# A change to a kernel

A Trainium2 kernel in raw Bass. Each change is traced through the code before it is run; then its result is given, and at the end why.

## The inputs

From the reference program:

~~~python
D_MODEL = 2048
BATCH = 1
SEQ = 256
DEPTH = 1
CHUNK = 64
D_MIX = D_MODEL
D_A = D_MIX // 2
D_B = D_MIX - D_A
GROUP_DIM = 64
N_GROUPS_A = D_A // GROUP_DIM
N_GROUPS_B = D_B // GROUP_DIM
CONV_A_WIDTH = 3
CONV_B_WIDTH = 31
D_IN = 3 * D_A + 2 * D_B
D_FF = 4 * D_MODEL
EPS = 1e-6
DEPTH_2 = 2
N_A_LAYERS = DEPTH_2 // 2
N_B_LAYERS = DEPTH_2 - N_A_LAYERS
RMS_EPS = 1e-6
E_A = D_MODEL
POOL_WINDOWS = (2, 4, 8, 16)
N_POOL_GROUPS = len(POOL_WINDOWS)
POOL_GROUP_DIM = E_A // N_POOL_GROUPS
HEAD_DIM = 128
HEADS_PER_GROUP = D_MODEL // HEAD_DIM
DILATED_PAIRS = ((128, 1), (512, 4), (2048, 16))
N_DIL_GROUPS = len(DILATED_PAIRS)
E_B = HEADS_PER_GROUP * HEAD_DIM
ROPE_THETA = 10000.0
NEG_INF = -1e30
_drawn_inputs = setup_inputs
def setup_inputs(seed=0):
    out = dict(first_inputs(seed))
    for name, value in second_inputs(seed + 1).items():
        if name != "x":
            out[name + "_2"] = value
    return out
def setup_inputs(seed=0):
    import zlib
    import numpy as np
    out = dict(_drawn_inputs(seed))
    spreads = {}
    factors = {'conv_b_bias': 2.733,
     'ln_b_gain': 5.51,
     'ln_b_bias': 6.906,
     'mix_post_gain': 3.548,
     'mlp_pre_gain': 4.074,
     'mlp_post_gain': 4.588,
     'norm_kv_2': 4.753,
     'norm_b_2': 4.571}
    for name, (base, spread) in spreads.items():
        noise = np.random.default_rng([zlib.crc32(name.encode()), seed]).standard_normal(out[name].shape)
        drawn = base * np.exp(spread * noise) if base else spread * noise
        out[name] = __import__('jax').numpy.asarray(drawn.astype(out[name].dtype))
    for name, factor in factors.items():
        out[name] = (out[name] * factor).astype(out[name].dtype)
    return out
~~~

## The kernel

This version passes the check below. Parts that the changes do not touch are left out, as marked.

~~~python
from contextlib import ExitStack
import numpy as np
import concourse.bass as bass
from concourse import mybir
from concourse.alu_op_type import AluOpType as ALU
F32 = mybir.dt.float32
F32R = mybir.dt.float32r
ACT = mybir.ActivationFunctionType
AX_X = mybir.AxisListType.X
P = 128
TOKENS = 256
HALVES = TOKENS // P
D = 2048
KT = D // P
D_A = D // 2
TILES_A = D_A // P
D_FF = 4 * D
# ... lines 18 to 20 left out
ROOT = D ** -0.5
HEADS = D // P
# ... lines 23 to 29 left out
BANK = 512
UNIT = 1024
RAW_SLOTS = 4
SPLIT_SLOTS = 8
NARROW = 256
WIDE = 512
SUPER = 1024
SUPERS = D_FF // SUPER
# ... lines 38 to 44 stand in the diff
CONV_OPS = 3 * TAPS_OUT
CONV_UNITS = 16
TAP_SLOTS = 4
ROW_CONV_B = 0
ROW_CONV_A = ROW_CONV_B + CONV_B
ROW_BIAS_B = ROW_CONV_A + CONV_A
ROW_LN_GAIN = ROW_BIAS_B + 1
ROW_LN_BIAS = ROW_LN_GAIN + 1
ROW_SCALE = ROW_LN_BIAS + 1
ROWS = ROW_SCALE + 2
class Signal:
    def __init__(self, sem):
        self.sem = sem
        self.count = 0
        self.values = {}
        self.counted = False
    def inc(self, *events, by=1):
        self.count += by
        for event in events:
            self.values[event] = self.count
        return self.sem, by
    def at(self, event):
        return self.sem, self.values[event] if self.counted else 1
# ... lines 68 to 72 left out
class Aside:
    def __init__(self):
        self.left = []
    def add(self, steps):
        self.left.append(steps)
    def begin(self, steps):
        next(steps)
        self.left.append(steps)
    def step(self):
        while self.left:
            try:
                next(self.left[0])
                return
            except StopIteration:
                self.left.pop(0)
    def finish(self):
        while self.left:
            self.step()
def run_all(steps):
    for _ in steps:
        pass
# ... lines 94 to 104 left out
        self.count = len(self.units)
        self.direct = False
        self.id = self.at = self.last = self.pair = self.bank = self.before = self.freed = None
def build(nc, t, out):
    ctx = ExitStack()
    with ctx:
        def sb(name, shape, dt=F32):
            return ctx.enter_context(nc.sbuf_tensor(name, shape, dt))
        signals = []
        def signal(name):
            signals.append(Signal(ctx.enter_context(nc.semaphore(name))))
            return signals[-1]
# ... lines 117 to 121 left out
        resid = sb("resid", [P, HALVES, D])
        wide_rows = sb("wide_rows", [P, HALVES, D])
        ident = sb("ident", [P, P])
        early = sb("early_tables", [P, TILES_A * ROWS + P])
        feature = early[:, 0:TILES_A * ROWS].rearrange("p (a b) -> p a b", a=TILES_A)
        mean_ones = early[:, TILES_A * ROWS:]
# ... lines 128 to 133 left out
        sumsq = sb("sumsq", [P, HALVES, 8])
        rstd = sb("rstd", [P, HALVES])
# ... lines 136 to 138 left out
        value = sb("value", [P, 2, BANK])
        banks = ctx.enter_context(nc.psum_tensor("job_banks", [P, 4, BANK], F32))
        aux = ctx.enter_context(nc.psum_tensor("aux_banks", [P, 4, BANK], F32))
        raw_ready = [signal(f"raw_ready{i}") for i in range(RAW_SLOTS)]
# ... lines 143 to 145 left out
        x_ready = [signal(f"x_ready{i}") for i in range(HALVES)]
# ... lines 147 to 151 left out
        rows_turned = signal("rows_turned")
# ... lines 153 to 155 left out
        weights_turned = signal("weights_turned")
        attended = signal("attended")
        high_done = signal("high_done")
        x_high = signal("x_high")
        part_copied = signal("part_copied")
        squared = signal("squared")
        kept = signal("kept")
# ... lines 163 to 168 stand in the diff
        centred_squared = signal("centred_squared")
        deviation = signal("deviation")
        exped = signal("exped")
        weighed = signal("weighed")
        pt_copied = signal("pt_copied")
        low_done = signal("low_done")
        x_low = signal("x_low")
        gathered = signal("gathered")
        taken = signal("taken")
        consts_made = signal("consts_made")
        mean_square = signal("mean_square")
        row_scaled = signal("row_scaled")
# ... lines 181 to 192 left out
        rstd_made = signal("rstd_made")
# ... lines 194 to 202 left out
        mix_b = [j for i in range(pairs) for j in (parts_in[4][i], parts_in[3][i])]
        mix_a = [j for i in range(pairs) for j in (parts_in[1][i], parts_in[2][i], parts_in[0][i])]
        begun = [Job(w_out, 0, TILES_A, c * WIDE, True) for c in range(EARLY)]
# ... lines 206 to 233 left out
        for job in mix_b[2:] + mix_a + group_jobs:
# ... lines 235 to 237 left out
        turns = 0
        for n, job in enumerate(order):
# ... lines 240 to 257 left out
        for job in ended + proj:
            job.freed = [(squared, (job.id, half)) for half in (0, 1)]
        for job in down[0] + vals:
# ... lines 261 to 268 left out
        for i, job in enumerate(group_jobs):
# ... lines 270 to 282 left out
        conv = wide_rows[:, 0, :].rearrange("p (j n) -> p j n", j=TILES_A)
        squares = wide_rows[:, 1, :].rearrange("p (j n) -> p j n", j=TILES_A)
# ... lines 285 to 290 left out
        silu_gate = wide_rows[:, :, :].rearrange("p h (j n) -> p (h j) n", n=TOKENS)
        key_t = resid[:, :, :].rearrange("p h (j n) -> p (h j) n", n=TOKENS)
# ... lines 293 to 296 left out
        mid = P // 2
        cos = rope[:, 0, :].unsqueeze(1).to_broadcast([P, 2, TOKENS])
        sin = rope[:, 1, :].unsqueeze(1).to_broadcast([P, 2, TOKENS])
        resid_dram = t["residual"].rearrange("(h p) n -> p h n", p=P)
        out_v = out.rearrange("b (h p) n -> p (b h) n", p=P)
        def scores_of(half):
            flat = aux[:, half:half + 2, :].rearrange("p a n -> p (a n)")[:, 0:(half + 1) * GROUPS * P]
            return flat.rearrange("p (g n) -> p g n", g=GROUPS)
# ... lines 305 to 310 stand in the diff
            return banks[:, bank, :] if bank < 4 else aux[:, bank - 2, :]
        def pair_of(job):
            return banks[:, 2 * job.pair:2 * job.pair + 2, :]
        def of_job(job):
            if job.direct:
                return bank_at(job.bank).rearrange("p (f n) -> p f n", f=2)
            return value_of(job)
        def there(e, job):
# ... lines 319 to 321 left out
        def value_of(job):
            return value[:, job.pair, :].rearrange("p (f n) -> p f n", f=2)
        def parts_of_x(buf, kts, halves):
            toks = slice(halves[0] * P, (halves[-1] + 1) * P)
            return bufs[buf][:, kts, 0, toks], bufs[buf][:, kts, 1, toks]
        BOTH = (0, 1)
        def four(c):
            return slice(4 * c, 4 * c + 4)
# ... lines 330 to 342 left out
        def sync(e):
            issued = 0
            def loads(upto):
                nonlocal issued
                while issued <= min(upto, total - 1):
                    n, slot = issued, issued % RAW_SLOTS
                    src, k = units[n]
                    dst = raw[:, slot, :].rearrange("p (k n) -> p k n", k=k)
                    if n >= RAW_SLOTS:
                        e.wait_ge(*low_done.at(n - RAW_SLOTS))
                    e.dma_start(dst, src).then_inc(*raw_ready[slot].inc(n, by=16))
                    issued += 1
            def through(job):
                loads(job.last + SPLIT_SLOTS + RAW_SLOTS - 1)
            def load_row(i, name, src):
# ... lines 358 to 367 stand in the diff
                     (staging[ROW_LN_GAIN:ROW_LN_GAIN + 1, :], t["ln_b_gain"]),
                     (staging[ROW_LN_BIAS:ROW_LN_BIAS + 1, :], t["ln_b_bias"]),
                     (staging[ROW_SCALE:ROW_SCALE + 2, :], t["scale_a_2"][0].rearrange("(a n) -> a n", a=2))]
            for dst, src in small:
                e.dma_start(dst, src).then_inc(*vectors_ready.inc("vectors", by=16))
            loads(SPLIT_SLOTS + RAW_SLOTS - 2)
            through(begun[-1])
            e.wait_ge(*x_low.at(("y_a", pairs - 1)))
            e.wait_ge(*x_low.at(("y_b", pairs - 1)))
            load_row(0, "mix_post", t["mix_post_gain"][0])
            load_row(1, "mlp_pre", t["mlp_pre_gain"][0])
# ... lines 379 to 381 left out
            load_row(0, "mlp_post", t["mlp_post_gain"][0])
            e.wait_ge(*row_scaled.at(("up", 1, 3)))
            load_row(1, "norm_a", t["norm_a_2"][0])
            through(up[1][-1])
            for dst, src in ((rope[:, :, :], t["c_rope"]), (masks[:, :, :], t["c_masks"]),
                             (counts[:, :, :], t["c_counts"])):
                e.dma_start(dst, src).then_inc(*const_ready.inc("consts", by=16))
            through(grp[-1][-1])
            e.wait_ge(*x_low.at(("pooled", N_POOL - 1)))
# ... lines 391 to 393 left out
            for i in range(HALVES):
                e.wait_ge(*squared.at(("x_a", len(proj_a) - 1, i)))
                e.dma_start(resid_dram[:, i, :], resid[:, i, :]).then_inc(*spilled[i].inc("x", by=16))
# ... lines 397 to 401 left out
            e.dma_start(resid[:, :, :], resid_dram).then_inc(*reloaded.inc("x", by=16))
            through(proj_b[-1])
            for half in range(HALVES):
                for c in (2, 0, 3, 1):
                    cols = PIECES[c]
                    e.wait_ge(*(finished if c < 2 else row_scaled).at(("final", half, c)))
                    e.dma_start(out_v[:, half, cols], wide_rows[:, half, cols]).then_inc(*stored.inc("out", by=16))
            e.wait_ge(*stored.at("out"))
        def tensor(e):
            aside = Aside()
            seen = set()
            def x_there(event):
                if event is not None and event not in seen:
                    seen.add(event)
                    e.wait_ge(*x_low.at(event))
# ... lines 417 to 421 left out
            def direct_unit(job, buf, first, u, comes):
# ... lines 423 to 430 left out
                for k in range(job.per_unit):
# ... lines 432 to 435 left out
                    for f in range(2):
                        cols = slice(f * P, (f + 1) * P)
                        e.matmul(o[:, f, :], wh[:, k, cols], xh, start=kt == 0 and f == 0, stop=False)
                        e.matmul(o[:, f, :], wh[:, k, cols], xl, start=False, stop=False)
                        made = e.matmul(o[:, f, :], wl[:, k, cols], xh, start=False,
                                        stop=kt == job.tiles - 1 and f == 1)
                made.then_inc(*unit_used.inc(n))
            def narrow_unit(job, buf, first, u, halves, low_halves, comes):
                n = job.at + u
                s = n % SPLIT_SLOTS
                wh = high[:, s, :].rearrange("p (k n) -> p k n", n=NARROW)
                wl = low[:, s, :].rearrange("p (k n) -> p k n", n=NARROW)
                x = bufs[buf]
                toks = slice(halves[0] * P, (halves[-1] + 1) * P)
                low_toks = slice(low_halves[0] * P, (low_halves[-1] + 1) * P) if low_halves else None
                e.wait_ge(*(low_done.at(n) if low_halves else high_done.at(n)))
                for k in range(job.per_unit):
                    kt = u * job.per_unit + k
                    for h in sorted(set(halves) | set(low_halves)):
                        x_there(comes(first + kt, h))
                    opens = kt == 0 and halves[0] == 0
                    for f in range(2):
                        bank = 2 * job.pair + f
                        if opens:
                            bank_free(job, f)
                        o = banks[:, bank, :].rearrange("p (a n) -> p a n", a=2)
                        if len(halves) == 2:
                            o_both, rhs = banks[:, bank, :], x[:, first + kt, :, :].rearrange("p a n -> p (a n)")
                        else:
                            o_both, rhs = o[:, :, toks], x[:, first + kt, :, toks]
                        made = e.matmul(o_both, wh[:, k, f * P:(f + 1) * P], rhs, start=opens, stop=False)
                    for f in range(2 if low_halves else 0):
                        o = banks[:, 2 * job.pair + f, :].rearrange("p (a n) -> p a n", a=2)
                        made = e.matmul(o[:, 0, low_toks], wl[:, k, f * P:(f + 1) * P], x[:, first + kt, 0, low_toks],
                                        start=False, stop=kt == job.tiles - 1)
                if halves[-1] == 1:
                    made.then_inc(*unit_used.inc(n))
            def narrow(job, buf, comes, first=0):
                for u in range(job.count):
                    if job.direct:
                        direct_unit(job, buf, first, u, comes)
# ... lines 477 to 507 stand in the diff
                soon, last = BEGUN[name]
                first_pass(two, "a", by_four(name), soon)
                next(turns)
                first_pass(two, "a", by_four(name), last)
                run_all(turns)
                second_pass(two, "a", by_four(name), soon + last)
            def wide_unit(job, buf, first, u, half, opens, closes, comes):
                n = job.at + u
                s = n % SPLIT_SLOTS
                wh = high[:, s, :].rearrange("p (k n) -> p k n", n=WIDE)
                wl = low[:, s, :].rearrange("p (k n) -> p k n", n=WIDE)
                o, x = bank_at(2 * job.pair + half), bufs[buf]
                toks = slice(half * P, (half + 1) * P)
# ... lines 521 to 524 left out
                for k in range(job.per_unit):
                    kt = u * job.per_unit + k
                    x_there(comes(first + kt, half))
# ... lines 528 to 530 left out
                    made = e.matmul(o, xl, wh[:, k, :], start=False, stop=closes and kt == job.tiles - 1)
                return made
            def wide(job, buf, comes, first=0, opens=True, closes=True):
                for u in range(job.count):
                    made = wide_unit(job, buf, first, u, 0, opens, closes, comes)
                    if u == job.count - 1:
                        made.then_inc(*unit_used.inc(("half", job.id)))
                    made = wide_unit(job, buf, first, u, 1, opens, closes, comes)
                    made.then_inc(*unit_used.inc(job.at + u))
                    aside.step()
            def wide_by_half(jobs, buf, comes, first, after_first):
                for half in range(HALVES):
                    for job in jobs:
                        for u in range(job.count):
                            made = wide_unit(job, buf, first, u, half, True, True, comes)
                            if half == 1:
                                made.then_inc(*unit_used.inc(job.at + u))
                                aside.step()
                            elif u == job.count - 1:
                                made.then_inc(*unit_used.inc(("half", job.id)))
                    if half == 0:
                        aside.begin(after_first())
            def turned(name, half, pause, each=1, before=None):
                for _ in range(pause):
                    yield
                n = wide_rows[:, half, :]
                for c in range(len(PIECES)):
                    e.wait_ge(*row_scaled.at((name, half, c)))
                    if before is not None:
                        x_there((*before, c))
                    for i in range(WIDE // P):
                        k = c * (WIDE // P) + i
                        made = e.transpose(aux[:, c, i * P:(i + 1) * P], n[:, k * P:(k + 1) * P], ident[:, :])
                    made.then_inc(*rows_turned.inc((name, half, c)))
                    if pause and (c + 1) % each == 0:
# ... lines 566 to 572 stand in the diff
                x_there(("mix", 1, 3))
                for j in range(TILES_A):
                    made = e.transpose(aux[:, 3, j * ROWS:(j + 1) * ROWS], staging[:, j * P:(j + 1) * P],
                                       ident[0:ROWS, 0:ROWS])
                made.then_inc(*features_turned.inc("features"))
            def mean_of(name, src, bank):
                e.wait_ge(*layer_normed.at(("summed", name)))
                e.matmul(aux[:, bank, 0:TOKENS], mean_ones[:, :], src, start=True, stop=True).then_inc(
                    *averaged.inc(name))
            def layer_norm():
                for _ in range(4):
                    yield
                e.wait_ge(*consts_made.at("ones"))
                mean_of("mean", squares[:, TILES_A - 1, :], 0)
                for _ in range(4):
                    yield
                mean_of("square", squares[:, 0, :], 1)
                yield
# ... lines 591 to 598 stand in the diff
                narrow(mix_b[2 * i + 1], "a", by_four("mix"))
                aside.add(convolve_pauses())
            aside.add(layer_norm())
            for job in mix_a:
                narrow(job, "a", by_four("mix"))
            def mixed_comes(k, h):
                return ("y_a", k // 2) if k < TILES_A else ("y_b", (k - TILES_A) // 2)
            for job in begun:
                if job.pair == 2:
                    x_there(("mix", 1, 2))
                    e.wait_ge(*features_made.at("features"))
                wide(job, "b", mixed_comes, 0, True, False)
            aside.finish()
            for job in ended:
                wide(job, "b", mixed_comes, TILES_A, False, True)
            def add_normed(name, half, pause):
                yield from turned(name, half, pause, 2)
# ... lines 616 to 663 left out
            def attend(head):
# ... lines 665 to 669 left out
                for half in range(HALVES):
# ... lines 671 to 677 left out
                    for g in range(GROUPS):
                        made = e.matmul(scores_of(half)[:, g, :], q[:, g, half * P:(half + 1) * P],
                                        key_t[:, head, 0:(half + 1) * P], start=True, stop=True)
                    made.then_inc(*scored.inc((head, half)))
# ... lines 682 to 686 left out
                for blk in range(3):
                    own = weights_of(min(blk, 1))[:, 0, max(blk - 1, 0) * P:max(blk, 1) * P]
                    made = e.transpose(aux[:, 3, blk * P:(blk + 1) * P], own, ident[:, :])
                made.then_inc(*weights_turned.inc(head))
                for _ in range(1 if head < HEADS - 4 else 2):
                    yield
                cols = slice(head * P, (head + 1) * P)
# ... lines 694 to 697 left out
                made = e.matmul(aux[:, 3, P:2 * P], wide_rows[:, 1, cols], pt_buf[:, 2 * P:3 * P],
                                start=False, stop=True)
                made.then_inc(*attended.inc(head))
# ... lines 701 to 723 left out
        def scalar(e):
# ... lines 725 to 727 left out
            def highs(upto):
                nonlocal highs_made
                while highs_made <= min(upto, total - 1):
                    n, r, s = highs_made, highs_made % RAW_SLOTS, highs_made % SPLIT_SLOTS
                    e.wait_ge(*raw_ready[r].at(n))
                    if n >= SPLIT_SLOTS:
                        e.wait_ge(*unit_used.at(n - SPLIT_SLOTS))
                    e.activation(high[:, s, :], raw[:, r, :], ACT.Copy).then_inc(*high_done.inc(n))
                    highs_made += 1
# ... lines 737 to 746 left out
            def part(job):
                e.wait_ge(*unit_used.at(job.last))
                part_there(job.pair)
                e.activation(part_of(job), pair_of(job)[:, :, TOKENS:2 * TOKENS], ACT.Copy).then_inc(
                    *part_copied.inc(job.id))
                part_free[job.pair] = (gathered, (job.id, 0))
            def squares_of(event, half, c, src, junk):
                e.activation(junk, src, ACT.Square, scale=ROOT, accum_out=sumsq[:, half, c:c + 1]).then_inc(*squared.inc(*event))
            def split(event, buf, kts, halves, src, scale=1.0):
                e.activation(parts_of_x(buf, kts, halves)[0], src, ACT.Copy, scale=scale).then_inc(*x_high.inc(event))
            def turned(name, half, buf, pause, each=1, free=None):
                for _ in range(pause):
                    yield
                for c in range(len(PIECES)):
                    e.wait_ge(*rows_turned.at((name, half, c)))
                    if free is not None and c == 0:
                        e.wait_ge(*unit_used.at(free))
                    split((name, half, c), buf, four(c), (half,), aux[:, c, :].rearrange("p (k n) -> p k n", n=P))
                    if pause and (c + 1) % each == 0:
                        yield
# ... lines 767 to 772 stand in the diff
            def squares_of_x(half, pieces):
# ... lines 774 to 787 stand in the diff
                e.wait_ge(*layer_normed.at(("centred", 1)))
                e.activation(squares, conv, ACT.Square).then_inc(*centred_squared.inc("all"))
                yield
                yield
                yield
                yield
                e.wait_ge(*averaged.at("square"))
                e.activation(inv, aux[:, 1, 0:TOKENS], ACT.Sqrt, bias=eps[:, 0:1]).then_inc(*deviation.inc("sqrt"))
                yield
                def split_normed(i):
                    two = slice(2 * i, 2 * i + 2)
                    e.wait_ge(*product.at(("y_b", i)))
                    split(("y_b", i), "b", slice(TILES_A + 2 * i, TILES_A + 2 * i + 2), BOTH, squares[:, two, :], 0.5)
                for i in range(pairs):
                    two = slice(2 * i, 2 * i + 2)
                    e.wait_ge(*layer_normed.at(("scaled", i)))
                    for j in (2 * i, 2 * i + 1):
                        e.activation(conv[:, j, :], conv[:, j, :], ACT.Identity, scale=column(ROW_LN_GAIN, j),
                                     bias=column(ROW_LN_BIAS, j)).then_inc(*normed.inc(j))
                    e.wait_ge(*normed.at(2 * i + 1))
                    e.activation(squares[:, two, :], conv[:, two, :], ACT.Tanh, scale=0.5).then_inc(
# ... lines 809 to 814 left out
            def convolve(i):
                tiles = (2 * i, 2 * i + 1)
                e.wait_ge(*g_made.at(i))
                if i == 0:
                    e.wait_ge(*features_made.at("features"))
# ... lines 820 to 822 left out
                for k in range(1, TAPS_OUT + 1):
# ... lines 824 to 829 left out
                    for f, j in enumerate(tiles):
                        made = e.activation(products_of(k)[:, f, :], gpad[:, j, tap:tap + TOKENS], ACT.Copy,
                                            scale=column(ROW_CONV_B + tap, j))
                    made.then_inc(*tapped.inc((i, k)))
# ... lines 834 to 837 left out
            for i in range(pairs):
# ... lines 839 to 847 left out
                e.activation(gate_tanh, of_job(gate), ACT.Tanh, scale=0.5).then_inc(*squashed.inc(("gate_b", i)))
# ... lines 849 to 853 left out
            for i in range(pairs):
# ... lines 855 to 857 left out
                if i:
                    e.wait_ge(*x_low.at(("y_a", i - 1)))
                e.activation(cvpad[:, :, CONV_A - 1:], of_job(c_job), ACT.Copy).then_inc(*kept.inc(("c", i)))
                units_of(v_job)
                for n in range(b_job.at, b_job.last + 1):
                    freed(n)
                    if n == b_job.at:
                        e.wait_ge(*product.at(("cv", i)))
                        for f in range(2):
                            e.activation(conv3[:, f, :], cvpad[:, f, 0:TOKENS], ACT.Copy,
                                         scale=column(ROW_CONV_A, 2 * i + f)).then_inc(*conv_begun.inc(("a", i, f)))
# ... lines 869 to 887 left out
            after = proj[0].at + SPLIT_SLOTS
# ... lines 889 to 910 left out
            def take_down(s, c, half):
                job, dst = down[s][c], wide_rows[:, half, PIECES[c]]
                if s == 0:
                    e.wait_ge(*unit_used.at(("half", job.id) if half == 0 else job.last))
                    e.activation(dst, banks[:, 2 * job.pair + half, :], ACT.Copy).then_inc(*kept.inc((job.id, half)))
# ... lines 916 to 939 left out
            after = down[s][2].at + SPLIT_SLOTS
# ... lines 941 to 958 left out
            for i, job in enumerate(pool_u):
# ... lines 960 to 964 left out
                if j == 0:
                    e.wait_ge(*(x_low.at(("pooled", g - 1)) if g else pads_made.at("pool")))
                e.activation(u_buf[:, 2 * j:2 * j + 2, POOL_PAD:], value_of(job), ACT.Copy).then_inc(
# ... lines 968 to 976 left out
            for kind, i, job in gates_and_groups:
# ... lines 978 to 988 left out
                e.activation(dst, value_of(job), ACT.Tanh, scale=0.5).then_inc(*squashed.inc(("pool_gate", i)))
                e.wait_ge(*product.at(("pool_gate", i)))
                for j in (2 * i, 2 * i + 1):
                    e.activation(silu_gate[:, j, :], silu_gate[:, j, :], ACT.Copy,
                                 scale=column(ROW_SCALE + j // TILES_A, j % TILES_A)).then_inc(*gate_scaled.inc(j))
# ... lines 994 to 1010 left out
            def keep_vals(c):
                job = vals[c]
                for half in range(HALVES):
                    e.wait_ge(*unit_used.at(("half", job.id) if half == 0 else job.last))
                    if c == 0:
                        e.wait_ge(*rows_turned.at(("queries", half, 3)))
                    e.activation(wide_rows[:, half, PIECES[c]], banks[:, 2 * job.pair + half, :],
                                 ACT.Copy).then_inc(*kept.inc((job.id, half)))
# ... lines 1019 to 1035 left out
            def attend(head):
# ... lines 1037 to 1045 left out
                for half in range(HALVES):
                    st, w = soft[:, half, :], weights_of(half)[:, 0, :]
                    e.wait_ge(*softened.at(("summed", head, half)))
                    e.activation(w, w, ACT.Copy, scale=st[:, 3:4]).then_inc(*weighed.inc((head, half)))
# ... lines 1050 to 1054 left out
                else:
                    e.wait_ge(*x_low.at(("grp", N_POOL - 1)))
                e.activation(pt_buf, aux[:, 3, 0:3 * P], ACT.Copy).then_inc(*pt_copied.inc(head))
# ... lines 1058 to 1075 left out
            def gated(i):
                job = gates[i]
                e.wait_ge(*gathered.at((job.id, 0)))
                e.activation(part_of(job), value_of(job), ACT.Tanh, scale=0.5).then_inc(*squashed.inc(("gate", i)))
# ... lines 1080 to 1093 left out
            def final_norm(half):
                e.wait_ge(*rstd_made.at(("final", half)))
                for c in range(2):
                    n = wide_rows[:, half, PIECES[c]]
                    e.wait_ge(*product.at(("final", half, c)))
                    e.activation(n, n, ACT.Copy, scale=rstd[:, half:half + 1]).then_inc(
# ... lines 1100 to 1109 left out
        def vector(e):
# ... lines 1111 to 1113 left out
            def lows(upto):
                nonlocal lows_made
                while lows_made <= min(upto, total - 1):
                    n, r, s = lows_made, lows_made % RAW_SLOTS, lows_made % SPLIT_SLOTS
                    e.wait_ge(*high_done.at(n))
                    e.tensor_tensor(low[:, s, :], raw[:, r, :], high[:, s, :].bitcast(F32),
                                    ALU.subtract).then_inc(*low_done.inc(n))
                    lows_made += 1
# ... lines 1122 to 1127 left out
            def gather(job):
# ... lines 1129 to 1132 left out
                e.tensor_tensor(value_of(job), pair_of(job)[:, :, 0:TOKENS], part_of(job), ALU.add).then_inc(
                    *gathered.inc((job.id, 0), (job.id, 1)))
            def split(event, buf, kts, halves, src, scale=1.0):
                hi, lo = parts_of_x(buf, kts, halves)
                e.wait_ge(*x_high.at(event))
                if scale == 1.0:
                    e.tensor_tensor(lo, src, hi.bitcast(F32), ALU.subtract).then_inc(*x_low.inc(event))
                else:
                    e.scalar_tensor_tensor(lo, src, scale, hi.bitcast(F32), ALU.mult, ALU.subtract).then_inc(
                        *x_low.inc(event))
            def mean_squares(name, half, summed):
                e.wait_ge(*squared.at(summed))
                e.wait_ge(*consts_made.at("summand"))
                e.tensor_reduce(sumsq[:, half, 7:8], sumsq[:, half, 0:len(PIECES) + 1], AX_X, ALU.add).then_inc(
                    *mean_square.inc((name, half)))
            def scale_rows(name, half, row, gain):
                h, n = resid[:, half, :], wide_rows[:, half, :]
                e.wait_ge(*rstd_made.at((name, half)))
                e.wait_ge(*row_ready[row].at(gain))
                for c, cols in enumerate(PIECES):
                    e.scalar_tensor_tensor(n[:, cols], h[:, cols], rstd[:, half:half + 1], rows[row][:, cols],
                                           ALU.mult, ALU.mult).then_inc(*row_scaled.inc((name, half, c)))
            def turned(name, half, buf, pause, each=1):
                for _ in range(pause):
                    yield
                for c in range(len(PIECES)):
                    split((name, half, c), buf, four(c), (half,), aux[:, c, :].rearrange("p (k n) -> p k n", n=P))
                    if pause and (c + 1) % each == 0:
                        yield
            e.memset(eps[:, :], EPS).then_inc(*consts_made.inc("eps"))
# ... lines 1163 to 1182 stand in the diff
                    for f in range(2):
                        j = 2 * i + f
                        if pauses_before(k, f):
                            yield
                        if k == 1:
                            e.wait_ge(*conv_begun.at(j))
                        else:
                            e.wait_ge(*conv_b_done.at(("sum", i, k - 1)))
                        e.scalar_tensor_tensor(conv[:, j, :], gpad[:, j, k:k + TOKENS], column(ROW_CONV_B + k, j),
                                               conv[:, j, :], ALU.mult, ALU.add).then_inc(*conv_b_done.inc((j, k)))
# ... lines 1193 to 1196 left out
                    e.tensor_tensor(conv[:, two, :], conv[:, two, :], products_of(k), ALU.add).then_inc(
                        *conv_b_done.inc(("sum", i, k)))
                yield
            def add_tiles(name, step, dst, a, b):
                e.tensor_tensor(squares[:, dst, :], a, b, ALU.add).then_inc(*layer_normed.inc((step, name)))
                e.wait_ge(*layer_normed.at((step, name)))
            def layer_norm():
# ... lines 1204 to 1213 left out
                for i in range(2):
                    part = conv[:, i * TILES_A // 2:(i + 1) * TILES_A // 2, :]
                    e.tensor_tensor(part, part, mean, ALU.subtract).then_inc(*layer_normed.inc(("centred", i)))
# ... lines 1217 to 1228 left out
                def scale_normed(i):
                    two = slice(2 * i, 2 * i + 2)
                    e.tensor_tensor(conv[:, two, :], conv[:, two, :], inv_twice, ALU.mult).then_inc(
                        *layer_normed.inc(("scaled", i)))
                def gate_normed(i):
                    two = slice(2 * i, 2 * i + 2)
                    e.wait_ge(*squashed.at(("y_b", i)))
                    e.scalar_tensor_tensor(squares[:, two, :], squares[:, two, :], 1.0, conv[:, two, :],
                                           ALU.add, ALU.mult).then_inc(*product.inc(("y_b", i)))
                def split_normed(i):
                    two = slice(2 * i, 2 * i + 2)
# ... lines 1240 to 1248 left out
            for i in range(pairs):
                gate, val = mix_b[2 * i:2 * i + 2]
                units_of(gate)
                if i == 0:
                    e.wait_ge(*features_turned.at("features"))
                    f = aux[:, 3, 0:TILES_A * ROWS].rearrange("p (a b) -> p a b", a=TILES_A)
                    for lo, hi, scale in ((ROW_CONV_B, ROW_CONV_A, 0.5), (ROW_CONV_A, ROW_SCALE, 1.0),
                                          (ROW_SCALE, ROWS, 0.5)):
                        e.tensor_scalar(feature[:, :, lo:hi], f[:, :, lo:hi], scale, None, ALU.mult).then_inc(
                            *features_made.inc("features"))
                    e.wait_ge(*row_scaled.at(("mix", 1, 3)))
# ... lines 1260 to 1271 left out
                e.scalar_tensor_tensor(gpad[:, 2 * i:2 * i + 2, CONV_B - 1:], gate_tanh, 1.0, of_job(val),
                                       ALU.add, ALU.mult).then_inc(*g_made.inc(i))
                aside.add(convolve(i))
            aside.add(layer_norm())
            def convolve_a(i):
                for k in range(1, CONV_A):
                    for f in range(2):
# ... lines 1279 to 1283 left out
                        e.scalar_tensor_tensor(conv3[:, f, :], cvpad[:, f, k:k + TOKENS],
                                               column(ROW_CONV_A + k, j), conv3[:, f, :],
                                               ALU.mult, ALU.add).then_inc(*conv_a_done.inc((j, k)))
            for i in range(pairs):
# ... lines 1288 to 1292 left out
                e.tensor_tensor(cvpad[:, :, CONV_A - 1:], cvpad[:, :, CONV_A - 1:], of_job(v_job),
                                ALU.mult).then_inc(*product.inc(("cv", i)))
# ... lines 1295 to 1301 left out
                e.tensor_tensor(conv3, of_job(b_job), conv3, ALU.mult).then_inc(*product.inc(("y_a", i)))
# ... lines 1303 to 1308 left out
            def take_normed(c, job, half):
                e.wait_ge(*unit_used.at(("half", job.id) if half == 0 else job.last))
                if c == 0 and half == 0:
                    e.wait_ge(*row_ready[0].at("mix_post"))
                    e.wait_ge(*x_high.at(("y_b", pairs - 1)))
                e.tensor_tensor(wide_rows[:, half, PIECES[c]], bank_at(2 * job.pair + half), rows[0][:, PIECES[c]],
                                ALU.mult).then_inc(*taken.inc((job.id, half)))
# ... lines 1316 to 1319 left out
            def add_normed(name, half, summed, meanwhile, last=None):
# ... lines 1321 to 1323 left out
                e.wait_ge(*rstd_made.at(((name, "post"), half)))
                for c, cols in enumerate(PIECES):
                    own = n[:, cols] if last is None or c < 3 else last
                    e.scalar_tensor_tensor(h[:, cols], own, rstd[:, half:half + 1], h[:, cols],
                                           ALU.mult, ALU.add).then_inc(*residual_added.inc((name, half, c)))
# ... lines 1329 to 1338 left out
            after = proj[0].at + SPLIT_SLOTS
# ... lines 1340 to 1352 left out
            def take_up(s, c):
# ... lines 1354 to 1357 left out
                e.scalar_tensor_tensor(v, v, 0.0, v, ALU.max, ALU.mult).then_inc(*product.inc(("z", s, c)))
# ... lines 1359 to 1361 left out
            def add_down(s, c, half):
                job, dst = down[s][c], wide_rows[:, half, PIECES[c]]
                if s > 0:
# ... lines 1365 to 1368 left out
                    e.tensor_tensor(dst, dst, banks[:, 2 * job.pair + half, :], ALU.add).then_inc(
# ... lines 1370 to 1399 left out
            after = down[s][2].at + SPLIT_SLOTS
# ... lines 1401 to 1603 left out
            def take_gained(c, half):
                cols = PIECES[c]
# ... lines 1606 to 1685 left out
~~~

## The check

Each version is built for the chip and then run in the instruction-level simulator with its race detector on. The run must end, and the outputs must be finite and agree with the reference within bounds. A version can fail by a data race, a semaphore race, a deadlock, NaN or inf, wrong values, a read of memory that it has not written, or a refusal by the build. The simulator fills memory that was never written with NaN and refuses most reads of bytes that still belong to an earlier tile.

## Change 1, to the kernel above

~~~diff
--- before.py
+++ after.py
@@ -38,7 +38,8 @@
 Z_TILES = SUPER // P
 PIECES = [slice(c, c + WIDE) for c in range(0, D, WIDE)]
 EARLY = 3
-LATE = 1
+WARMING = 18
+MIX_BEGUN = (0, 1, 2, 3)
 BEGUN = {"up": ((0, 4, 1, 2, 3), (5,)), "pool": ((0, 4, 1, 2), (3,))}
 MASKED = -1e30
 TAPS_OUT = 15
@@ -163,6 +164,9 @@
         conv_begun = signal("conv_begun")
         tapped = signal("tapped")
         normed = signal("normed")
+        gain_ready = signal("gain_ready")
+        gain_turned = signal("gain_turned")
+        gain_kept = signal("gain_kept")
         finished = signal("finished")
         squashed = signal("squashed")
         gate_scaled = signal("gate_scaled")
@@ -305,6 +309,7 @@
         def weights_of(half):
             lo = half * GROUPS * P
             return e_flat[:, lo:lo + (half + 1) * GROUPS * P].rearrange("p (g n) -> p g n", g=GROUPS)
+        gain_rows, gain_columns = value[0:KT, 0, 0:P], value[:, 1, 0:KT]
         def column(row, j):
             return feature[:, j, row:row + 1]
         def bank_at(bank):
@@ -358,10 +363,9 @@
                 e.dma_start(rows[i], src.partition_broadcast(P)).then_inc(*row_ready[i].inc(name, by=16))
             x_in = t["x"][0].rearrange("(h p) n -> p h n", p=P)
             e.dma_start(resid[:, 0, :], x_in[:, 0, :]).then_inc(*x_ready[0].inc("x", by=16))
-            load_row(0, "mix_pre", t["mix_pre_gain"][0])
-            loads(RAW_SLOTS - 1)
+            loads(RAW_SLOTS - 2)
             e.dma_start(resid[:, 1, :], x_in[:, 1, :]).then_inc(*x_ready[1].inc("x", by=16))
-            loads(SPLIT_SLOTS - 1)
+            loads(RAW_SLOTS)
             small = [(staging[ROW_CONV_B:ROW_CONV_B + CONV_B, :], t["conv_b_w"][0]),
                      (staging[ROW_CONV_A:ROW_CONV_A + CONV_A, :], t["conv_a_w"][0]),
                      (staging[ROW_BIAS_B:ROW_BIAS_B + 1, :], t["conv_b_bias"]),
@@ -477,31 +481,19 @@
                     else:
                         narrow_unit(job, buf, first, u, BOTH, BOTH, comes)
                     aside.step()
-            def narrow_by_half(two, buf, comes, between, after=None):
-                def low_later(job, u):
-                    return job is two[1] or u >= job.count - LATE
-                for job in two:
-                    for u in range(job.count):
-                        narrow_unit(job, buf, 0, u, (0,), () if low_later(job, u) else (0,), comes)
-                        aside.step()
-                between()
-                for job in two:
-                    for u in range(job.count):
-                        narrow_unit(job, buf, 0, u, (1,), BOTH if low_later(job, u) else (1,), comes)
-                        aside.step()
-                    if after is not None and job is two[0]:
-                        after()
             def first_pass(two, buf, comes, order):
                 for i in order:
                     job, u = two[i // two[0].count], i % two[0].count
                     narrow_unit(job, buf, 0, u, (0,), (), comes)
                     aside.step()
-            def second_pass(two, buf, comes, begun):
+            def second_pass(two, buf, comes, begun, after=None):
                 for j, job in enumerate(two):
                     for u in range(job.count):
                         halves = (1,) if j * job.count + u in begun else BOTH
                         narrow_unit(job, buf, 0, u, halves, BOTH, comes)
                         aside.step()
+                    if after is not None and job is two[0]:
+                        after()
             def narrow_past_norm(two, name):
                 turns = turned(name, 1, 1, 2, (name, 0))
                 next(turns)
@@ -566,7 +558,12 @@
                         yield
             def by_four(name):
                 return lambda k, h: (name, h, k // 4)
+            e.wait_ge(*consts_made.at("ones"))
+            for _ in range(WARMING):
+                e.matmul(banks[:, 2, 0:P], mean_ones[:, :], mean_ones[:, :], start=True, stop=True)
             e.wait_ge(*ident_ready.at("ident"))
+            e.wait_ge(*gain_ready.at("mix_pre"))
+            e.transpose(banks[:, 3, 0:KT], gain_rows, ident[0:KT, 0:KT]).then_inc(*gain_turned.inc("mix_pre"))
             run_all(turned("mix", 0, 1))
             def features():
                 e.wait_ge(*vectors_ready.at("vectors"))
@@ -591,8 +588,14 @@
                 yield
                 for _ in range(pairs):
                     yield
-            aside.begin(turned("mix", 1, 7, 4, ("mix", 0)))
-            narrow_by_half(mix_b[0:2], "a", by_four("mix"), aside.finish, features)
+            turns = turned("mix", 1, 1, 2, ("mix", 0))
+            next(turns)
+            e.wait_ge(*gain_kept.at("mix_pre"))
+            first_pass(mix_b[0:2], "a", by_four("mix"), MIX_BEGUN[:-1])
+            next(turns)
+            first_pass(mix_b[0:2], "a", by_four("mix"), MIX_BEGUN[-1:])
+            run_all(turns)
+            second_pass(mix_b[0:2], "a", by_four("mix"), MIX_BEGUN, features)
             aside.add(convolve_pauses())
             for i in range(1, pairs):
                 narrow(mix_b[2 * i], "a", by_four("mix"))
@@ -767,6 +770,8 @@
             def turned_piece(name, half, c):
                 e.wait_ge(*rows_turned.at((name, half, c)))
                 split((name, half, c), "a", four(c), (half,), aux[:, c, :].rearrange("p (k n) -> p k n", n=P))
+            e.dma_start(gain_rows, t["mix_pre_gain"][0].rearrange("(a n) -> a n", a=KT)).then_inc(
+                *gain_ready.inc("mix_pre", by=16))
             e.dma_start(ident[:, :], t["c_ident"]).then_inc(*ident_ready.inc("ident", by=16))
             e.wait_ge(*consts_made.at("ones"))
             e.activation(rstd[:, 0:1], mean_ones[:, 0:1], ACT.Tanh).then_inc(*squashed.inc("table"))
@@ -774,14 +779,33 @@
                 e.wait_ge(*x_ready[half].at("x"))
                 for c, cols in tuple(enumerate(PIECES))[pieces]:
                     squares_of([("mix", half, c)], half, c, resid[:, half, cols], wide_rows[:, half, cols])
+            def turned_with_gain(half, c):
+                e.wait_ge(*rows_turned.at(("mix", half, c)))
+                for i in range(WIDE // P):
+                    k = c * (WIDE // P) + i
+                    high_of_x = parts_of_x("a", slice(k, k + 1), (half,))[0]
+                    e.activation(high_of_x, aux[:, c:c + 1, i * P:(i + 1) * P], ACT.Copy,
+                                 scale=gain_columns[:, k:k + 1]).then_inc(*x_high.inc(("mix", half, c, i)))
             squares_of_x(0, slice(0, 2))
+            e.wait_ge(*gain_turned.at("mix_pre"))
+            e.activation(gain_columns, banks[:, 3, 0:KT], ACT.Copy).then_inc(*gain_kept.inc("mix_pre"))
             highs(0)
-            for n, _ in enumerate(turned("mix", 0, "a", 1)):
-                if n > 0:
-                    highs(min(n, RAW_SLOTS - 1))
-            squares_of_x(1, slice(0, 4))
+            e.wait_ge(*gain_kept.at("mix_pre"))
+            turned_with_gain(0, 0)
+            highs(1)
+            turned_with_gain(0, 1)
+            highs(2)
+            turned_with_gain(0, 2)
+            squares_of_x(1, slice(0, 2))
+            turned_with_gain(0, 3)
+            highs(RAW_SLOTS - 1)
+            turned_with_gain(1, 0)
+            highs(RAW_SLOTS)
+            turned_with_gain(1, 1)
+            turned_with_gain(1, 2)
+            highs(RAW_SLOTS + 1)
+            turned_with_gain(1, 3)
             highs(SPLIT_SLOTS - 1)
-            run_all(turned("mix", 1, "a", 0))
             def layer_norm():
                 for _ in range(4):
                     yield
@@ -1163,20 +1187,45 @@
             e.memset(sumsq[:, :, len(PIECES):len(PIECES) + 1], EPS).then_inc(*consts_made.inc("summand"))
             e.memset(mean_ones[:, :], 1.0 / D_A).then_inc(*consts_made.inc("ones"))
             e.wait_ge(*squashed.at("table"))
-            e.wait_ge(*x_ready[0].at("x"))
-            for c in (2, 3):
-                x = resid[:, 0, PIECES[c]]
-                e.tensor_tensor_reduce(wide_rows[:, 0, PIECES[c]], x, x, 1.0 / D, 0.0, ALU.mult, ALU.add,
-                                       sumsq[:, 0, c:c + 1]).then_inc(*mean_square.inc(("mix", 0, c)))
-            e.wait_ge(*mean_square.at(("mix", 0, 3)))
+            def squares_of_x(half, pieces):
+                e.wait_ge(*x_ready[half].at("x"))
+                for c in pieces:
+                    x = resid[:, half, PIECES[c]]
+                    e.tensor_tensor_reduce(wide_rows[:, half, PIECES[c]], x, x, 1.0 / D, 0.0, ALU.mult, ALU.add,
+                                           sumsq[:, half, c:c + 1]).then_inc(*mean_square.inc(("mix", half, c)))
+                e.wait_ge(*mean_square.at(("mix", half, pieces[-1])))
+            def scaled_by_norm(half):
+                e.wait_ge(*rstd_made.at(("mix", half)))
+                for c, cols in enumerate(PIECES):
+                    e.tensor_scalar(wide_rows[:, half, cols], resid[:, half, cols], rstd[:, half:half + 1], None,
+                                    ALU.mult).then_inc(*row_scaled.inc(("mix", half, c)))
+            def turned_with_gain(half, c):
+                for i in range(WIDE // P):
+                    k = c * (WIDE // P) + i
+                    hi, lo = parts_of_x("a", slice(k, k + 1), (half,))
+                    e.wait_ge(*x_high.at(("mix", half, c, i)))
+                    made = e.scalar_tensor_tensor(lo, aux[:, c:c + 1, i * P:(i + 1) * P], gain_columns[:, k:k + 1],
+                                                  hi.bitcast(F32), ALU.mult, ALU.subtract)
+                made.then_inc(*x_low.inc(("mix", half, c)))
+            squares_of_x(0, (2, 3))
             mean_squares("mix", 0, ("mix", 0, 1))
-            scale_rows("mix", 0, 0, "mix_pre")
-            for n, _ in enumerate(turned("mix", 0, "a", 1)):
-                lows(min(n, RAW_SLOTS - 1))
-            mean_squares("mix", 1, ("mix", 1, 3))
-            scale_rows("mix", 1, 0, "mix_pre")
-            lows(RAW_SLOTS)
-            run_all(turned("mix", 1, "a", 0))
+            scaled_by_norm(0)
+            e.wait_ge(*gain_kept.at("mix_pre"))
+            turned_with_gain(0, 0)
+            lows(0)
+            turned_with_gain(0, 1)
+            squares_of_x(1, (2, 3))
+            turned_with_gain(0, 2)
+            mean_squares("mix", 1, ("mix", 1, 1))
+            turned_with_gain(0, 3)
+            scaled_by_norm(1)
+            turned_with_gain(1, 0)
+            lows(1)
+            turned_with_gain(1, 1)
+            lows(2)
+            turned_with_gain(1, 2)
+            lows(3)
+            turned_with_gain(1, 3)
             def convolve(i):
                 two = slice(2 * i, 2 * i + 2)
                 for k in range(1, TAPS_OUT + 1):
~~~

### Trace

1. Hunks in order.
- Constants: `LATE` goes; `WARMING = 18` and `MIX_BEGUN = (0, 1, 2, 3)` come.
- New signals `gain_ready`, `gain_turned`, `gain_kept`.
- `gain_rows = value[0:KT, 0, 0:P]` ([16,128]); `gain_columns = value[:, 1, 0:KT]` ([128,16]).
- sync: the "mix_pre" row load goes; loads through unit 2, x half 1, loads through unit 4.
- tensor: `narrow_by_half` goes; `second_pass` gains `after`.
- tensor: 18 matmuls into `banks[:, 2, 0:P]`; gain transpose into `banks[:, 3, 0:KT]`.
- tensor: `mix_b[0:2]` runs through `first_pass`, `second_pass`, interleaved with half-1 transposes into `aux`.
- scalar: gain DMA, copy of bank 3 to `gain_columns`, per-tile scaled splits, new order of `highs`.
- vector: squares of pieces 2, 3 for both halves, `scaled_by_norm`, per-tile low parts, new order of `lows`.

2. New operands. The transpose reads 16 partitions by 128 columns with `ident[0:KT, 0:KT]`, the same form as `features()`, and writes [128,16] fp32. `gain_rows` is written by the DMA, and PE waits `gain_ready`. `gain_columns` is written by scalar after `gain_turned`; scalar and vector both wait `gain_kept` before using it. `k` runs 0..15, and column k of partition p is gain[128k+p], matching tile k after the transpose. The warming matmuls read `mean_ones` after `consts_made.at("ones")`; output is 128 columns of bank 2. The vector `scalar_tensor_tensor` has one PSUM tensor input, one SBUF input and an SBUF pointer scalar, all from partition 0: legal.

3. Banks 2 and 3. Can a job overwrite bank 3 before scalar copies it? `e.wait_ge(*gain_kept.at("mix_pre"))` stands before the first `first_pass`. Bank 2's warming writes precede the job matmuls on PE, and the Trainium skill, "PSUM — Partial Sum Buffer", states that matmuls complete in program order. The job's `start=opens` reopens the bank. Closed.

4. Does sync block before x half 1? `loads(2)` issues units 0-2 with no wait, then x1. `loads(4)` issues unit 3, then unit 4 waits `low_done.at(0)`. Vector's `lows(0)` follows `turned_with_gain(0, 0)` and needs `highs(0)`, which scalar issues earlier. Later `loads(10)` comes after the small DMAs; unit 5 waits `low_done(1)`.

5. Order of the three engines, by hand. PE: T(0,0..3); with four units per job (16 tiles of 256 columns, 1024 per unit), first pass on units 0,1,2 of the gate job; T(1,0),T(1,1); unit 3; T(1,2),T(1,3); second pass.
- Scalar: split(0,0), highs 1, split(0,1), highs 2, split(0,2), squares(1, 0-1), split(0,3), highs 3, split(1,0), highs 4, split(1,1), split(1,2), highs 5, split(1,3), highs 6-7.
- Vector: low(0,0), lows 0, low(0,1), squares(1, 2-3), low(0,2), mean_squares waiting `squared ("mix",1,1)`, low(0,3), scale half 1, low(1,0), lows 1, low(1,1), lows 2, low(1,2), lows 3, low(1,3).
- First pass has empty `low_halves`, so unit u waits `high_done(u)` and `x_low("mix",0,u)` only. Units 0-2 are met without half 1's transposes.
- highs 4 needs raw 4, which needs `low_done(0)`: early. highs 5 needs raw 5, needing `low_done(1)`: vector issues it after low(1,0), which needs T(1,0), which needs `row_scaled("mix",1,0)`: met. highs 6, 7 need `low_done(2)`, `low_done(3)`, both issued before low(1,3).
- T(1,2) follows unit 3, which waits `high_done(3)` and `x_low("mix",0,3)`: both earlier.
No cycle among printed lines. The producer of `rstd_made("mix", half)` is left out.

6. Second pass. Gate units 0-3 are in `begun`: halves (1,), low halves both, `opens` false since `halves[0] == 1`; the first pass opened at kt 0. The half-1 columns had their bits cleared by that `start` and are overwritten at kt 0, then accumulated. Value job: indices 4-7, `BOTH`, opens at kt 0. It waits `low_done(4..7)`; old `lows(RAW_SLOTS)` is gone, and the following vector `units_of` and `freed` are left out. `unit_used.inc(n)` fires once per unit, as `halves[-1] == 1`. `features` runs after the gate job with `x_there(("mix", 1, 3))` before writing `aux` bank 3.

7. `aux` reuse. T(1,c) waits `x_there(("mix",0,c))`; `x_low` is attached to the last of four vector ops, each behind its scalar op. Both readers of the bank are finished. `wide_rows[:, 1]` junk writes: scalar's are covered by `squared`, vector's by `mean_square`, before `scaled_by_norm(1)`. Half 0 likewise.

8. `value` reuse. Can a gather or direct write reach `value[:, 1]` while `gain_columns` is read? The first gather follows `unit_used` of the gate job's last unit, whose matmuls wait `x_low("mix",1,3)`, the last reader. `gain_rows` is read by the transpose before `gain_kept`. Ordered.

9. Row 0. The "mix_post" load was formerly a second write of `rows[0]`; it is now the first, and the count on `row_ready[0]` is recomputed by `Signal`. `scale_rows` no longer reads "mix_pre".

10. Scalar and vector on one `aux` bank. Before, each piece c had one scalar read of the whole bank, then one vector read after `x_high`: never together. Now scalar waits once, `rows_turned.at(("mix", half, c))`, and issues four activations reading `aux[:, c:c + 1, i * P:(i + 1) * P]`, each raising `x_high("mix", half, c, i)`. Vector waits per i only. Trip i=0 of piece (0,0): vector may read columns 0-127 of `aux` bank 0 once `x_high(…,0)` arrives, while scalar reads columns 128-255 of the same bank, all 128 partitions. Scalar's trip 1 has no wait on vector. Trips 1 and 2 overlap scalar's trips 2 and 3 in the same way; only vector's trip 3 is behind every scalar read. The Trainium skill, "PSUM — Partial Sum Buffer", states that two engines on one bank and quadrant collide, a scalar read against a vector read and disjoint columns included, and that guards must go by bank, not address. No line orders these reads, and vector stands waiting at that point, so the overlap is the natural schedule.

11. Weighing. Deadlock, operand legality and first reads close on printed lines, except for the producer of `rstd_made` and vector's `units_of` and `freed`, which are left out. The unordered pair is step 10: scalar and vector reading `aux` bank 0 together in `turned_with_gain(0, 0)`, the first use of the new code, repeated for all eight pieces. The forecast is a PSUM bank conflict reported as a race; the remaining doubt is whether the detector flags read against read.

Verdict before the run: it fails with a data race (chance of passing: 35 in 100).

### Result

The version failed with a data race.

~~~text
PsumBankConflict: PSUM bank conflict (core 0): DVE READ(aux_banks) and the earlier Activation READ(aux_banks) both use PSUM bank 4, partitions 0-31, and nothing orders them: the earlier instruction is Activation instruction #11 and engine DVE is only synchronized with Activation instructions through #8.
Prior Instruction I-1506 : ACT Activation out=[dt.float32r@act_a_set+1536:[[8192, 128], [1, 128]]] in=[dt.float32@aux_banks_set+384:[[2048, 128], [1, 128]], 0, dt.float32@value_set+515:[[1024, 128], [1, 1]], 0] func=ActivationFunctionType.Copy  update:S[x_high]++1
Current Instruction I-4806 : DVE TensorScalarPtr wait:S[x_high]>=1 out=[dt.float32r@act_a_set+256:[[8192, 128], [1, 128]]] in=[dt.float32@aux_banks_set:[[2048, 128], [1, 128]], dt.float32@value_set+512:[[1024, 128], [1, 1]], dt.float32@act_a_set:[[8192, 128], [1, 128]]] op0=AluOpType.mult reverse0=False op1=AluOpType.subtract reverse1=False apply_transpose=False is_tensor_scalar_addr=False is_scalar_tensor_tensor=True is_tensor_tensor_scan=False negate_second_output=False 
~~~

## Trying a fix

Step 10 found this. PSUM bank 4 is `aux` bank 0: the DVE read at offset 0 is vector's trip 0, released through Activation #8; the Activation read at offset 384, #11, is scalar's trip 3. Vector must wait for that last trip before its first read of each piece.

~~~diff
--- before.py
+++ after.py
@@ -1201,8 +1201,8 @@
                                     ALU.mult).then_inc(*row_scaled.inc(("mix", half, c)))
             def turned_with_gain(half, c):
+                e.wait_ge(*x_high.at(("mix", half, c, WIDE // P - 1)))
                 for i in range(WIDE // P):
                     k = c * (WIDE // P) + i
                     hi, lo = parts_of_x("a", slice(k, k + 1), (half,))
-                    e.wait_ge(*x_high.at(("mix", half, c, i)))
                     made = e.scalar_tensor_tensor(lo, aux[:, c:c + 1, i * P:(i + 1) * P], gain_columns[:, k:k + 1],
                                                   hi.bitcast(F32), ALU.mult, ALU.subtract)
~~~

Scalar issues the four activations of a piece in order and waits on vector for none of them, so the later wait closes all eight pieces without a cycle. Scalar's next piece reads another bank, and tensor rewrites a bank only behind `x_low`. No count or space changes. The remaining risk is a second fault hidden behind this early one, likely in the left-out `lows` calls or producer of `rstd_made`. Chance of passing: 86 in 100.

The patched version passed the check.

The run confirms that one wait per piece, placed behind scalar's last read, lets the version pass, and that the forecast's doubts about the left-out `lows` calls and `rstd_made` hid nothing the check reports; the patched version was not run on a chip. The patch cures the fault. It gives up the overlap of the two engines' reads inside a piece. The first three `x_high` increments of each piece no longer have a wait of their own in the printed lines; the wait for the fourth's count includes them.

## Why change 1 failed

The rule comes from the Trainium skill, "PSUM — Partial Sum Buffer": two engines that access one bank and quadrant at the same time collide, read against read and disjoint columns included. In the earlier kernel `split` read a whole bank in one scalar instruction, and vector's `x_high.at(event)` wait put its read behind it. By the same page a chip is harmed when the reads coincide: status 1004 and wrong read data (not run).

The trace in hindsight. Step 10 decided it: right bank, engines, piece and cause. It paired vector's trip 0 with scalar's read of columns 128-255; the message pairs it with a later trip's read, which is equally unordered. The result settles step 11's doubt: the detector flags read against read. Steps 5 and 6 left the producer of `rstd_made` and vector's `units_of` and `freed` unseen. Step 5's four units per job was inferred from `UNIT` and `NARROW`, since the `Job` lines are left out. The patched version keeps every other changed line, so steps 2 to 9 hid no fault that the simulator reports. The trace named no second fault.

To carry over. When a change cuts one PSUM read into several finer instructions with a signal for each, check whether a second engine can then read the same bank and quadrant while the first still has reads pending. Every access of the one engine to that bank and quadrant must be ordered before or after every access of the other, even for reads of disjoint columns. Where the first engine waits for nothing of the second's, as here, the second engine's wait must cover the first engine's last access.
